# A change to a kernel

A Trainium2 kernel in raw Bass. Each change is traced through the code before it is run; then its result is given, and at the end why.

## The inputs

From the reference program:

~~~python
D_MODEL = 1024
BATCH = 1
SEQ = 256
DEPTH = 1
DEC_BATCH = 8
DEC_SEQ = 1
PAST_LEN = 2048
PAGE_SIZE = 128
N_META = 16
D_MIX = 2 * D_MODEL
D_SSM = D_MIX // 2
D_CONF = D_MIX - D_SSM
SSD_HEAD_DIM = 64
SSD_HEADS = D_SSM // SSD_HEAD_DIM
SSD_GROUPS = 2
SSD_STATE = 128
SSD_CONV = 4
SSD_CONV_DIM = D_SSM + 2 * SSD_GROUPS * SSD_STATE
CHUNK = 128
CONF_WIDTH = 31
N_EXPERTS = 32
TOP_K = 4
D_FF = D_MODEL
SWIGLU_LIMIT = 7.0
SWIGLU_ALPHA = 1.702
MOE_BLOCK = 128
EPS = 1e-5
D_IN_PROJ = D_SSM + SSD_CONV_DIM + SSD_HEADS + 2 * D_CONF
kernel_name = 'hymba_ssd_conformer_moe_step'
F32 = jnp.float32
~~~

The reference program's inputs, by name, type and shape:

~~~text
x_prompt: float32 [1, 256, 1024]
x_sample: float32 [8, 1, 1024]
state_ssm: float32 [1, 8, 16, 64, 128]
state_ssd_conv: float32 [1, 8, 3, 1536]
state_conf_conv: float32 [1, 8, 30, 1024]
meta_tokens: float32 [16, 1024]
g_mix: float32 [1, 1024]
w_in: float32 [1, 1024, 4624]
conv_ssd_w: float32 [1, 4, 1536]
conv_ssd_b: float32 [1, 1536]
dt_bias: float32 [1, 16]
a_log: float32 [1, 16]
d_skip: float32 [1, 16]
g_ssd_norm: float32 [1, 1024]
conv_conf_w: float32 [1, 31, 1024]
conv_conf_b: float32 [1, 1024]
ln_conf_g: float32 [1, 1024]
ln_conf_b: float32 [1, 1024]
w_out: float32 [1, 2048, 1024]
g_ffn: float32 [1, 1024]
w_router: float32 [1, 1024, 32]
b_router: float32 [1, 32]
w_gate: float32 [1, 32, 1024, 1024]
b_gate: float32 [1, 32, 1024]
w_up: float32 [1, 32, 1024, 1024]
b_up: float32 [1, 32, 1024]
w_down: float32 [1, 32, 1024, 1024]
b_down: float32 [1, 32, 1024]
g_final: float32 [1024]
~~~

## The kernel

This version passes the check below. Parts that the changes do not touch are left out, as marked.

~~~python
from contextlib import ExitStack
import concourse.bass as bass
from concourse import mybir
from concourse.alu_op_type import AluOpType as ALU
F32 = mybir.dt.float32
I32 = mybir.dt.int32
U32 = mybir.dt.uint32
ACT = mybir.ActivationFunctionType
AX = mybir.AxisListType.X
P = 128
D = 1024
KT = D // P
META, SEQ, NB = 16, 256, 8
TP = META + SEQ
T = TP + NB
TN = SEQ + NB
HEADS, HD, NST, GROUPS = 16, 64, 128, 2
HPG = HEADS // GROUPS
XBC = D + 2 * GROUPS * NST
XT_ = XBC // P
CW, SW = 31, 4
# ... lines 22 to 30 left out
X_TILE, Z_TILE, TILES = 2 * KT, 2 * KT + XT_, 3 * KT + XT_
NCH = TILES // 4
TILE_COLS = ([c + P * m for m in range(KT) for c in (COL_VAL, COL_GATE)] + [COL_X + P * m for m in range(XT_)]
             + [COL_Z + P * m for m in range(KT)])
VEC_PARTS = (("gmx", KT), ("gxb", XT_), ("gsn", KT), ("gcb", KT), ("glg", KT), ("glb", KT), ("gff", KT), ("gxw", SW * XT_),
             ("cw", KT * CW), ("wdt", KT * HEADS), ("wr", KT * NE), ("brt", NE), ("dtb", HEADS), ("aneg", HEADS), ("dsk", KT), ("gfi", KT))
# ... lines 37 to 40 left out
def build(nc, I, O):
    ctx = ExitStack()
    with ctx:
# ... lines 44 to 47 left out
        def view(t, off, *dims):
            n = 1
            for d in dims:
                n *= d
            a = t[:, off:off + n]
            if len(dims) == 1:
                return a
            names = "abc"[:len(dims)]
            return a.rearrange("p (" + " ".join(names) + ") -> p " + " ".join(names),
                               **dict(zip(names, dims)))
        def flat(ap):
            names = " ".join("abcd"[:len(ap.shape) - 1])
            return ap.rearrange(f"p {names} -> p ({names})")
        def bc(ap, axis, n):
            a = ap.unsqueeze(axis)
            s = list(a.shape)
            s[axis] = n
            return a.to_broadcast(s)
        PIECE = 2 * D
        NP = 12
        ring = sb("ring", NP * PIECE)
        extra = sb("extra", 4 * PIECE)
        acts = sb("acts", 16400)
        small = sb("small", 4000)
        ps = ctx.enter_context(nc.psum_tensor("ps", [P, 8, 512], F32))
        PAD = CW - 1 - META
        uT = view(acts, 0, KT, T)
        cbuf = view(acts, 2240, KT, PAD + TP)
        csmp = view(acts, 4528, KT, NB, CW)
        xa = view(acts, 6512, XT_, T)
        xsq = view(acts, 6512, KT, T)
        conv = view(acts, 9872, KT, TN)
        yT = view(acts, 11984, KT, TN)
        xT_in = view(acts, 14096, KT, T)
        accT = xT_in[:, :, META:T]
        ysq = view(acts, 0, KT, TN)
        csq = view(acts, 2240, KT, TN)
        zT = view(ring, 0, KT, TN)
# ... lines 86 to 91 stand in the diff
        dtx = view(ring, 5184, HEADS, HD)
        hT = view(ring, 6208, HEADS, HD)
        btok = view(ring, 7232, GROUPS, NST)
        hT2 = view(ring, 7616, HPG, HD)
        NST_IN = 4
        dtxb = [view(ring, 12288 + D * s, HEADS, HD) for s in range(NST_IN)]
        state = [view(ring, 8192 + D * s, HEADS, HD) for s in range(NST_IN)]
        so = [0]
        def sm(*dims):
            n = 1
            for d in dims:
                n *= d
# ... lines 104 to 106 left out
        ident, tri, tri_s, ones, mean_w = sm(P), sm(P), sm(P), sm(P), sm(P)
# ... lines 108 to 115 left out
        xw, cw = vec("gxw", SW, XT_), vec("cw", KT, CW)
# ... lines 117 to 120 left out
        acum = sm(2, HEADS)
# ... lines 122 to 125 left out
        xsmp, xsprod = sm(XT_, NB, SW), sm(XT_, NB, SW)
        xtail = sm(XT_, SW - 1 + NB)
# ... lines 128 to 133 left out
        cbm = flat(sgt)[:, 0:4 * P].rearrange("p (u t) -> p u t", u=4)
        dec_u = [dte[:, u, 0:HPG] for u in range(4)]
        cdec_u = [dtw[:, u, 0:HPG] for u in range(4)]
# ... lines 137 to 151 left out
        oe, ob, prior = view(acts, 1944, OVER), view(acts, 1968, OVER), view(acts, 1992, OVER)
        ole = view(acts, 2016, OVER, NE)
        SG = view(acts, D + 256, TN)
        S = view(acts, 9872, 3, CAP)
# ... lines 156 to 162 left out
        logit, top8 = view(acts, c0 + 204, 3, NE), view(acts, c0 + 300, 3, 8)
        topf, topw = view(acts, c0 + 324, 3, TOPK), view(acts, c0 + 336, 3, TOPK)
        eq, mask = view(acts, 4400, 3, TOPK, NE), view(acts, c0 + 476, 3, NE)
        tmp96 = view(acts, c0 + 572, 3, NE)
        cntf, nbo, cum = view(acts, c0 + 668, NE), view(acts, c0 + 700, NE), view(acts, c0 + 732, NE)
        oslot = view(acts, c0 + 1037, 3)
        topi = view(acts, c0 + 1040, 3, 8).bitcast(U32)
        zero32 = view(acts, c0 + 1073, NE)
        cnti = view(acts, c0 + 1111, NE + 2).bitcast(I32)
        rsum, nmax = view(acts, c0 + 1105, 3), view(acts, c0 + 1108, 3)
        yo = view(acts, 10928, KT, TN)
        fsq = view(acts, 6512, KT, TN)
# ... lines 175 to 181 stand in the diff
                 "xs_tr dtx_ready dtx_out sh_new sh_y sy_ready yg_ready ysq_ready yvar_mm yr_ready yn_ready "
                 "wo_y_landed wo_conf_landed wo_used wo_mm acc_ready h_tr hsq_ready hr_v hstd_ready xn_ready lg_mm nm_ready topexp "
                 "mask_ready gates_ready lgt_ready lt_mm pos_mm cnt_ready ht_done ht_ready xt_done xt_ready xg_out oh_ready "
                 "rows_zeroed rows_loaded xg_done sg_tr pick_done gp_ready sc_done gate_done g_ready hdn_ready "
                 "y_back p_ready acc_done s_ready rank_ready sg_ready sort_mm order_ready o_list sig_ready gate_used gate_half up_first piece_used o_tab f_ready f_out fsq_ready fss_mm frstd_ready iota_ready").split()
        ev = {n: sem(n) for n in names}
        landed = [sem(f"pair_landed{i}") for i in range(NP // 2)]
        win_landed = [sem(f"win_landed{i}") for i in range(5)]
        st_in = [sem(f"state_landed{s}") for s in range(NST_IN)]
        spread_in = [sem(f"spread_landed{s}") for s in range(NST_IN)]
        sh_out = [sem(f"state_out{s}") for s in range(NST_IN)]
        block = ctx.enter_context(nc.Block())
        WIN_BUF = (0, 1, 2, 3, 4, 0, 1, 2, 3)
        WIN_PLACE = ((extra, 0), (extra, 4096), (ring, 16384), (ring, 20480), (ring, 12288))
        def win(c):
            t, o = WIN_PLACE[WIN_BUF[c]]
            return view(t, o, KT, 512)
        def win_row(c):
            t, o = WIN_PLACE[WIN_BUF[c]]
# ... lines 201 to 207 stand in the diff
        def wout_row(q):
            return view(ring if q < 4 else extra, (16384 if q < 4 else 0) + (q % 4) * PIECE, PIECE)
        def piece(p):
            return view(ring, p * PIECE, 2, D)
        def pair_row(q):
            return view(ring, 2 * q * PIECE, 2 * PIECE)
        LAST_BANK = (6, 4, 2, 6)
        rowsum_d = nc.dram_tensor("row_sums", (2, HEADS, P), F32, kind="Internal").ap()
        dtx_d = nc.dram_tensor("dtx_rows", (NB, D), F32, kind="Internal").ap()
        expert_w = I["w_experts"]
        def expert_pair(e, q):
            return expert_w[bass.ds(e, 1), q].rearrange("o p n -> p (o n)")
        tok = [(0, P), (P, P), (2 * P, NB)]
        NR = CW - 1
        CONV_SETS = ((0, 1), (2, 3), (4, 5, 6, 7))
        ROUNDS = NR * len(CONV_SETS)
        UNIT_R = ((78, 79, 81), (81, 82, 84), (84, 85, 87), (87, 88, 90))
        @block.sync
        def _(sp):
            for h, e_ in enumerate(("x_lo", "x_hi")):
                sp.dma_start(flat(xT_in[:, 4 * h:4 * h + 4, :]), I["x_cm"][:, 4 * T * h:4 * T * (h + 1)]).then_inc(ev[e_], 16)
# ... lines 229 to 234 left out
            def load_state(b):
                sp.dma_start(flat(state[b % NST_IN]), I["state_t"][b]).then_inc(st_in[b % NST_IN], 16)
            load_win(0)
            sp.dma_start(flat(csmp), I["csmp_in"]).then_inc(ev["csmp_loaded"], 16)
            load_win(1)
            load_win(2)
            sp.dma_start(flat(xsmp), I["xsmp_in"]).then_inc(ev["xsmp_loaded"], 16)
            load_win(3)
            load_win(4)
            for c in range(5, NCH):
                sp.wait_ge(ev["win_done"], 4 * (c - 4))
                load_win(c)
                if c == 6:
                    sp.wait_ge(ev["rowsum_ready"], 1)
                    sp.dma_start(rowsum_d.rearrange("c h t -> h c t"), acT[0:HEADS]).then_inc(ev["rowsum_out"], 16)
                    sp.wait_ge(ev["rowsum_out"], 16)
                    sp.dma_start(view(ring, 8192, 4 * D), rowsum_d.rearrange("c h t -> (c h t)").partition_broadcast(P)
                                 ).then_inc(ev["rowsum_landed"], 16)
            sp.wait_ge(ev["win_done"], 4 * 6)
            load_wout(4, ev["wo_conf_landed"])
            load_wout(5, ev["wo_conf_landed"])
            sp.wait_ge(ev["win_done"], 4 * 7)
            load_wout(6, ev["wo_conf_landed"])
            load_wout(7, ev["wo_conf_landed"])
            sp.wait_ge(ev["win_done"], 4 * 8)
            load_wout(0, ev["wo_y_landed"])
            load_wout(1, ev["wo_y_landed"])
            sp.wait_ge(ev["win_done"], 4 * 9)
            load_wout(2, ev["wo_y_landed"])
            load_wout(3, ev["wo_y_landed"])
            def spread(b):
                sp.dma_start(flat(dtxb[b % NST_IN]), dtx_d[b].partition_broadcast(P)).then_inc(spread_in[b % NST_IN], 16)
# ... lines 267 to 270 left out
            sp.dma_start(O["ssm_p_t"], flat(hT)).then_inc(ev["hT_out"], 16)
            sp.wait_ge(ev["dtx_ready"], 1)
            sp.dma_start(dtx_d, flat(dtx[0:NB])).then_inc(ev["dtx_out"], 16)
# ... lines 274 to 276 left out
            for b in range(NB):
                sp.wait_ge(ev["sh_new"], b + 1)
                sp.dma_start(O["ssm_s_t"][b], flat(state[b % NST_IN])).then_inc(sh_out[b % NST_IN], 16)
# ... lines 280 to 324 left out
            for q in range(4):
                sp.wait_ge(ev["f_ready"], 2 * q + 2)
                sp.dma_start(O["y_t"][:, 2 * TN * q:2 * TN * (q + 1)], flat(yo[:, 2 * q:2 * q + 2, :])).then_inc(ev["f_out"], 16)
# ... lines 328 to 331 left out
        def _(g):
            for t, base, op in ((ident, 0, ALU.not_equal), (tri, 0, ALU.is_gt), (tri_s, 0, ALU.is_ge)):
# ... lines 334 to 337 left out
            for t, op in ((ident, ALU.not_equal), (tri, ALU.is_gt), (tri_s, ALU.is_ge)):
# ... lines 339 to 342 left out
            nc.gpsimd.memset(cbuf[:, :, 0:PAD], 0.0).then_inc(ev["consts"], 1)
# ... lines 344 to 355 left out
            for q in range(4):
                g.drain()
                nc.gpsimd.tensor_copy(eye4[32 * q:32 * q + NE, :], ident[32 * q:32 * q + NE, 32 * q:32 * q + NE])
# ... lines 359 to 365 left out
        def _(a):
            act = nc.scalar.activation
            a.dma_start(vecs, I["vecs"]).then_inc(ev["vec_loaded"], 16)
# ... lines 369 to 373 left out
            a.wait_ge(ev["x_lo"], 16)
            for m in range(4):
                act(xsq[:, m, :], xT_in[:, m, :], ACT.Square, scale=1.0 / 32).then_inc(ev["sq_a"], 1)
            a.wait_ge(ev["consts"], 1)
            a.wait_ge(ev["stat_mm"], 1)
            act(xrstd, ps[:, 6, 0:T], ACT.Ln, bias=eps_c)
            a.drain()
            act(xrstd, xrstd, ACT.Exp, scale=-0.5).then_inc(ev["xr_ready"], 1)
            tables(SIGMOID)
            a.wait_ge(ev["vec_loaded"], 16)
            def gate_out(m):
                a.wait_ge(ev["win_done"], 2 * m + 2)
                if m >= 2:
                    a.wait_ge(ev["glu_done"], m - 1)
                act(sgt[:, m % 2, :], ps[:, tile_bank(2 * m + 1), 0:T], ACT.Sigmoid).then_inc(ev["gsig_ready"], 1)
            def first_wide_tap(m):
                a.wait_ge(ev["glu_done"], m + 1)
                act(conv[:, m, 0:SEQ], cbuf[:, m, 0:SEQ], ACT.Identity, scale=cw[:, m, 0:1], bias=gcb[:, m:m + 1]
                    ).then_inc(ev["ctap_ready"], 1)
            gate_out(0)
            gate_out(1)
            first_wide_tap(0)
            first_wide_tap(1)
            tables(LN_EXP)
            a.wait_ge(ev["dt_v"], 1)
            act(dte, dta, ACT.Exp, scale=-1.0).then_inc(ev["dt_exp"], 1)
            act(aneg, aneg, ACT.Exp).then_inc(ev["dt_exp"], 1)
            a.wait_ge(ev["dt_v"], 2)
            act(dta, dtw, ACT.Ln).then_inc(ev["dt_exp"], 1)
            tables(SIGMOID)
            for m in range(2, KT):
# ... lines 405 to 413 stand in the diff
            act(dec[0:META, :], dec[0:META, :], ACT.Exp).then_inc(ev["meta_exp"], 1)
            decays(0)
            decays(1)
            a.dma_start(O["conf_s_t"], flat(csmp)).then_inc(ev["kept_out"], 16)
            a.dma_start(O["conf_p_t"], cbuf[:, :, PAD + TP - (CW - 1):PAD + TP]).then_inc(ev["kept_out"], 16)
            def narrow_first(x):
                b_ = tile_bank(X_TILE + x)
                a.wait_ge(ev["win_done"], X_TILE + x + 1)
                act(xtail[:, x, :], ps[:, b_, TP - (SW - 1):T], ACT.Copy)
                if x == 0:
                    a.wait_ge(ev["xsmp_loaded"], 16)
                act(xsmp[:, x, :, SW - 1], ps[:, b_, TP:T], ACT.Copy).then_inc(ev["xtail_out"], 1)
                act(xa[:, x, 0:TP], ps[:, b_, 0:TP], ACT.Identity, scale=xw[:, SW - 1, x:x + 1], bias=gxb[:, x:x + 1]
                    ).then_inc(ev["xtap_ready"], 1)
            def narrow_silu(x):
                a.wait_ge(ev["xconv_done"], x + 1)
                act(xa[:, x, 0:TP], xa[:, x, 0:TP], ACT.Silu).then_inc(ev["xa_ready"], 1)
# ... lines 431 to 436 stand in the diff
            a.wait_ge(ev["xtail_out"], XT_)
            a.dma_start(O["ssd_p_t"], flat(xtail)).then_inc(ev["kept_out"], 16)
            a.dma_start(O["ssd_s_t"], flat(xsmp)).then_inc(ev["kept_out"], 16)
            def z_tiles(first, last):
                for z in range(first, last):
                    a.wait_ge(ev["win_done"], Z_TILE + z + 1)
                    act(zT[:, z, :], ps[:, tile_bank(Z_TILE + z), 0:TN], ACT.Silu).then_inc(ev["z_out"], 1)
            a.wait_ge(ev["conv_done"], 1)
            z_tiles(0, 2)
            narrow_silu(XT_ - 2)
            narrow_silu(XT_ - 1)
            a.wait_ge(ev["xs_pre"], 1)
            act(xa[:, :, TP:T], xa[:, :, TP:T], ACT.Silu).then_inc(ev["xa_ready"], 1)
# ... lines 450 to 457 left out
            for h in range(2):
                a.wait_ge(ev["yg_ready"], h + 1)
                act(ysq[:, 4 * h:4 * h + 4, 0:SEQ], yT[:, 4 * h:4 * h + 4, 0:SEQ], ACT.Square, scale=1.0 / 32
                    ).then_inc(ev["ysq_ready"], 1)
            for h in range(2):
                a.wait_ge(ev["cent_ready"], h + 1)
                act(flat(csq[:, 4 * h:4 * h + 4, :]), flat(conv[:, 4 * h:4 * h + 4, :]), ACT.Square, scale=1.0 / 32
                    ).then_inc(ev["csq_ready"], 1)
            a.wait_ge(ev["yvar_mm"], 1)
            act(sgt[:, :, 0:SEQ], ps[:, 6, :].rearrange("p (g t) -> p g t", g=GROUPS), ACT.Ln, scale=2.0, bias=eps_c)
            a.drain()
            act(sgt[:, :, 0:SEQ], sgt[:, :, 0:SEQ], ACT.Exp, scale=-0.5).then_inc(ev["yr_ready"], 1)
            a.wait_ge(ev["var_mm"], 1)
            act(rstd3, ps[:, 1, 0:TN], ACT.Ln, bias=eps_c)
            a.drain()
            act(rstd3, rstd3, ACT.Exp, scale=-0.5).then_inc(ev["lr_ready"], 1)
            tables(SILU)
            for m in range(KT):
                a.wait_ge(ev["norm_ready"], m // 4 + 1)
                act(conv[:, m, :], conv[:, m, :], ACT.Silu, scale=glg[:, m:m + 1], bias=glb[:, m:m + 1]
# ... lines 478 to 480 left out
            act(ysq[:, :, SEQ:TN], yT[:, :, SEQ:TN], ACT.Square, scale=1.0 / 32).then_inc(ev["ysq_ready"], 1)
            a.wait_ge(ev["yvar_mm"], 2)
            act(sgt[:, :, SEQ:TN], ps[:, 7, 128:128 + 2 * NB].rearrange("p (g t) -> p g t", g=GROUPS), ACT.Ln, scale=2.0, bias=eps_c)
            a.drain()
            act(sgt[:, :, SEQ:TN], sgt[:, :, SEQ:TN], ACT.Exp, scale=-0.5).then_inc(ev["yr_ready"], 1)
            tables(SQRT)
            def token_major(m):
                a.wait_ge(ev["h_tr"], m + 1)
                act(xn[:, 0:2, P * m:P * (m + 1)], ps[:, 1 + m % 2, 0:2 * P].rearrange("p (j d) -> p j d", j=2), ACT.Copy)
                act(xn[0:NB, 2, P * m:P * (m + 1)], ps[0:NB, 1 + m % 2, 2 * P:3 * P], ACT.Copy).then_inc(ev["xn_ready"], 1)
            for m in range(KT):
                a.wait_ge(ev["acc_ready"], m + 1)
                act(hsq[:, m, :], accT[:, m, :], ACT.Square, scale=1.0 / 32).then_inc(ev["hsq_ready"], 1)
# ... lines 494 to 497 left out
            act(stat[:, 2, 0:2], ps[:, 3, 0:128].rearrange("p (j e) -> p j e", j=2)[:, :, NE], ACT.Sqrt, bias=eps_c)
            act(stat[0:NB, 2, 2:3], ps[0:NB, 3, 128 + NE:129 + NE], ACT.Sqrt, bias=eps_c[0:NB]).then_inc(ev["hstd_ready"], 1)
# ... lines 500 to 502 left out
            for j, (c, r) in enumerate(tok):
                act(topw[0:r, j, :], top8[0:r, j, 0:TOPK], ACT.Exp, bias=nmax[0:r, j:j + 1],
                    accum_out=rsum[0:r, j:j + 1])
                a.drain()
            act(stat[:, 3, 0:3], stat[:, 0, 0:3], ACT.Copy).then_inc(ev["topexp"], 1)
            tables(SIGMOID)
            def inputs_out(i2, b):
                a.wait_ge(ev["xg_done"], i2 + 1 + b)
                act(xg[:, 512 * b:512 * (b + 1)], ps[:, 4 + b, :], ACT.Copy).then_inc(ev["xg_out"], 1)
            def sigmoid(i2):
                for b in range(2):
                    a.wait_ge(ev["g_ready"], i2 + 1 + b)
                    act(sig[:, 512 * b:512 * (b + 1)], ge[:, 512 * b:512 * (b + 1)], ACT.Sigmoid, scale=ALPHA
                        ).then_inc(ev["sig_ready"], 1)
            def hidden_out(i2, b):
                a.wait_ge(ev["ht_done"], i2 + 1 + b)
                act(hT_e[:, 512 * b:512 * (b + 1)], ps[:, b, :], ACT.Copy).then_inc(ev["ht_ready"], 1)
            def output_out(n):
                a.wait_ge(ev["piece_used"], n * 8 + 8)
                for b in range(2):
                    act(ys[:, 512 * b:512 * (b + 1)], ps[:, 4 + b, :], ACT.Copy).then_inc(ev["y_back"], 1)
            def inputs_out_s(i2):
                a.wait_ge(ev["xg_done"], i2 + 2)
                act(xg[:, 0:256], ps[:, 4, 0:256], ACT.Copy).then_inc(ev["xg_out"], 2)
            def sigmoid_s(i2):
                a.wait_ge(ev["g_ready"], i2 + 2)
                act(sig[:, 0:256], ge[:, 0:256], ACT.Sigmoid, scale=ALPHA).then_inc(ev["sig_ready"], 2)
            def hidden_out_s(i2):
                a.wait_ge(ev["ht_done"], i2 + 2)
                act(hT_e[:, 0:256], ps[:, 0, 0:256], ACT.Copy).then_inc(ev["ht_ready"], 2)
            def output_out_s(n):
                a.wait_ge(ev["piece_used"], n * 8 + 8)
                act(ys[:, 0:256], ps[:, 4, 0:256], ACT.Copy).then_inc(ev["y_back"], 2)
            def gates_out(n):
                a.wait_ge(ev["pick_done"], n + 1)
                act(gp, ps[:, 7, 0:TN], ACT.Copy).then_inc(ev["gp_ready"], 1)
# ... lines 539 to 556 left out
            def final_squares(m):
                pair = (accT.rearrange("p (h m) t -> p m h t", h=2)[:, m], fsq.rearrange("p (h m) t -> p m h t", h=2)[:, m])
                act(pair[1], pair[0], ACT.Square, scale=1.0 / 32).then_inc(ev["fsq_ready"], 1)
# ... lines 560 to 574 left out
            act(frstd, ps[:, 0, 0:TN], ACT.Ln, bias=eps_c)
            a.drain()
            act(frstd, frstd, ACT.Exp, scale=-0.5).then_inc(ev["frstd_ready"], 1)
        @block.vector
        def _(v):
            V = nc.vector
            TT, TS, STT = V.tensor_tensor, V.tensor_scalar, V.scalar_tensor_tensor
            V.memset(dtt, 0.0)
            V.memset(dtd, 0.0)
            for b_ in (1, 3, 5):
                V.memset(ps[:, b_, :], 0.0)
            v.wait_ge(ev["x_hi"], 16)
            for m in range(4, KT):
                STT(xsq[:, m, :], xT_in[:, m, :], 1.0 / D, xT_in[:, m, :], ALU.mult, ALU.mult).then_inc(ev["sq_v"], 1)
            v.wait_ge(ev["vec_loaded"], 16)
            v.wait_ge(ev["xr_ready"], 1)
# ... lines 591 to 605 stand in the diff
                            ).then_inc(ev["tap_added"], 1)
            def glu(m):
                if m == 0:
                    v.wait_ge(ev["csmp_loaded"], 16)
                    v.wait_ge(ev["consts"], 1)
                v.wait_ge(ev["gsig_ready"], m + 1)
                val = ps[:, tile_bank(2 * m), :]
                TT(cbuf[:, m, PAD:PAD + TP], val[:, 0:TP], sgt[:, m % 2, 0:TP], ALU.mult)
                TT(csmp[:, m, :, CW - 1], val[:, TP:T], sgt[:, m % 2, TP:T], ALU.mult).then_inc(ev["glu_done"], 1)
            glu(0)
            glu(1)
            wide_conv(0, 4)
# ... lines 618 to 622 left out
            TT(dtt, dtt, bc(dtb, 1, 4), ALU.add)
# ... lines 624 to 649 left out
            STT(dta, dtt, -1.0, bc(aneg, 1, 4), ALU.mult, ALU.mult)
            TT(wr, wr, bc(gff, 2, NE), ALU.mult)
            v.drain()
            TT(decd[0:NB], bc(dta[0:NB, 2, :], 1, NB), bc(ident[0:NB, 0:NB], 2, HEADS), ALU.mult).then_inc(ev["dt_ready"], 1)
# ... lines 654 to 658 left out
            V.tensor_copy(acT[0:HEADS], ps[0:HEADS, 7, 192:448].rearrange("p (c t) -> p c t", c=2)).then_inc(ev["rowsum_ready"], 1)
            V.tensor_copy(acum, am[:, 0:2, :])
# ... lines 661 to 671 left out
            def exponents(u):
                c, g_ = u // 2, u % 2
                if u == 0:
                    v.wait_ge(ev["rowsum_landed"], 16)
                for k in range(HPG):
                    h = TS(Mh[u][:, k, :], Ce[u][:, k, :], acum[:, c, HPG * g_ + k:HPG * g_ + k + 1], 0.0, ALU.subtract, ALU.min)
                h.then_inc(ev["d_ready"], 1)
            exponents(0)
            exponents(1)
            v.drain()
            TT(cprod, csmp, bc(cw, 2, NB), ALU.mult)
            v.drain()
            V.tensor_reduce(conv[:, :, SEQ:TN], cprod, AX, ALU.add)
            v.drain()
            TT(conv[:, :, SEQ:TN], conv[:, :, SEQ:TN], bc(gcb, 2, NB), ALU.add).then_inc(ev["conv_done"], 1)
            def narrow_conv(x2, rounds):
                for s in range(1, SW):
                    for x in (x2, x2 + 1):
                        if s == 1:
                            v.wait_ge(ev["xtap_ready"], x + 1)
                        else:
                            v.wait_ge(ev["narrow_added"], 2 * x2 + 2 * (s - 2) + x - x2 + 1)
                        h = STT(xa[:, x, s:TP], ps[:, tile_bank(X_TILE + x), 0:TP - s], xw[:, SW - 1 - s, x:x + 1], xa[:, x, s:TP],
                                ALU.mult, ALU.add)
                        h.then_inc(ev["xconv_done" if s == SW - 1 else "narrow_added"], 1)
                    if s < SW - 1:
                        wide_conv(rounds[s - 1], rounds[s])
            wide_conv(49, 54)
            narrow_conv(0, (54, 56, 58))
            wide_conv(58, 60)
            narrow_conv(2, (60, 62, 63))
            narrow_conv(4, (63, 65, 66))
            narrow_conv(6, (66, 68, 69))
            narrow_conv(8, (69, 71, 72))
            narrow_conv(10, (72, 74, 75))
            v.wait_ge(ev["xtail_out"], XT_)
            TT(xsprod, xsmp, bc(xw.rearrange("p k m -> p m k"), 2, NB), ALU.mult)
            v.drain()
# ... lines 710 to 717 stand in the diff
                    TT(xdt[0:r, 8 * h:8 * h + 8, :], ps[0:r, 1 + h, :].rearrange("p (h d) -> p h d", h=HPG),
                       bc(dtt[0:r, g_, 8 * h:8 * h + 8], 2, HD), ALU.mult)
                V.tensor_copy(flat(btok[0:r]), ps[0:r, 5, 0:256]).then_inc(ev["xdt_ready"], 1)
# ... lines 721 to 738 stand in the diff
                V.tensor_copy(hT[:, 8 * g_:8 * g_ + 8, :], ps[:, 7 - g_, :].rearrange("p (h d) -> p h d", h=HPG)
                              ).then_inc(ev["hT_ready"], 1)
            rows_of_chunk(1, P, 0)
            unit_factors(1)
            wide_conv(76, 78)
            for u in range(4):
                c, g_ = u // 2, u % 2
                if u == 2:
                    rows_of_chunk(2, P, 1)
                v.drain()
                TT(xdec[:, 8 * g_:8 * g_ + 8, :], xdt[:, 8 * g_:8 * g_ + 8, :], bc(dec_u[u], 2, HD), ALU.mult
                   ).then_inc(ev["xdec_ready"], 1)
                TT(hT2, hT[:, 8 * g_:8 * g_ + 8, :], bc(cdec_u[u], 2, HD), ALU.mult).then_inc(ev["decay_done"], 1)
                wide_conv(UNIT_R[u][0], UNIT_R[u][1])
                if u < 2:
                    unit_factors(u + 2)
                v.wait_ge(ev["y_mm"], u + 1)
                for k in range(4):
                    m = 4 * g_ + k
                    h = STT(yT[:, m, c * P:(c + 1) * P], xa[:, m, META + c * P:META + (c + 1) * P], dsk[:, m:m + 1],
                            ps[:, 6 - 2 * g_, k * P:(k + 1) * P], ALU.mult, ALU.add)
                h.then_inc(ev["y_ready"], 1)
                v.wait_ge(ev["st_mm"], 3 + u)
                v.wait_ge(ev["decay_done"], u + 1)
                TT(hT[:, 8 * g_:8 * g_ + 8, :], hT2,
# ... lines 764 to 769 stand in the diff
                v.wait_ge(st_in[b % NST_IN], 16 * (b // NST_IN + 1))
                TT(s, s, bc(decb[:, b, :], 2, HD), ALU.mult)
                v.drain()
                v.wait_ge(spread_in[b % NST_IN], 16 * (b // NST_IN + 1))
                for g_ in range(GROUPS):
                    half = flat(s[:, 8 * g_:8 * g_ + 8, :])
                    h = STT(half, flat(dtxb[b % NST_IN][:, 8 * g_:8 * g_ + 8, :]), xa[:, KT + g_, TP + b:TP + b + 1], half, ALU.mult, ALU.add)
                h.then_inc(ev["sh_new"], 1)
            TT(sdt, xa[:, 0:KT, TP:T], bc(dsk, 2, NB), ALU.mult)
            v.wait_ge(ev["xs_tr"], 1)
            TT(dtx[0:NB], ps[0:NB, 1:3, :].rearrange("p a (h d) -> p (a h) d", d=HD), bc(dtt[0:NB, 2, :], 2, HD), ALU.mult
               ).then_inc(ev["dtx_ready"], 1)
            v.wait_ge(ev["z_out"], KT)
            v.drain()
            for h in range(2):
                TT(yT[:, 4 * h:4 * h + 4, 0:SEQ], yT[:, 4 * h:4 * h + 4, 0:SEQ], zT[:, 4 * h:4 * h + 4, 0:SEQ], ALU.mult
                   ).then_inc(ev["yg_ready"], 1)
            v.wait_ge(ev["mean_mm"], 1)
            for h in range(2):
                TT(conv[:, 4 * h:4 * h + 4, :], conv[:, 4 * h:4 * h + 4, :], bc(ps[:, 0, 0:TN], 1, 4), ALU.subtract
# ... lines 790 to 794 left out
            for h in range(2):
                TT(conv[:, 4 * h:4 * h + 4, :], conv[:, 4 * h:4 * h + 4, :], bc(rstd3, 1, 4), ALU.mult
                   ).then_inc(ev["norm_ready"], 1)
            for b in range(2, NB):
# ... lines 799 to 801 left out
                if b < 6:
                    for m in (2 * b - 4, 2 * b - 3):
                        STT(yT[:, m, 0:SEQ], yT[:, m, 0:SEQ], gsn[:, m:m + 1], sgt[:, m // 4, 0:SEQ], ALU.mult, ALU.mult)
            v.wait_ge(ev["sh_y"], NB)
            last = yT[:, :, SEQ:TN]
            TT(last, ps[:, 7, 0:KT * NB].rearrange("p (m b) -> p m b", m=KT), sdt, ALU.add).then_inc(ev["sy_ready"], 1)
            v.drain()
            TT(last, last, zT[:, :, SEQ:TN], ALU.mult).then_inc(ev["yg_ready"], 1)
            v.wait_ge(ev["yr_ready"], 2)
            TT(last.rearrange("p (g m) b -> p g m b", g=GROUPS), last.rearrange("p (g m) b -> p g m b", g=GROUPS),
               bc(sgt[:, :, SEQ:TN], 2, 4), ALU.mult)
            v.drain()
            TT(last, last, bc(gsn, 2, NB), ALU.mult).then_inc(ev["yn_ready"], 1)
# ... lines 815 to 845 left out
            TT(eq, bc(bc(iota_f[:, 0:NE], 1, TOPK), 1, 3), bc(topf, 3, NE), ALU.is_equal)
# ... lines 847 to 851 left out
            TT(topw, topw, bc(rsum, 2, TOPK), ALU.mult)
            v.drain()
            TT(eq, eq, bc(topw, 3, NE), ALU.mult)
# ... lines 855 to 907 left out
            def take_inputs(i2):
                for b in range(2):
                    v.wait_ge(ev["xt_done"], i2 + 1 + b)
                    TT(xT[:, 512 * b:512 * (b + 1)].rearrange("p (c h s) -> p c h s", c=4, h=2),
                       ps[:, 2 + b, :].rearrange("p (c h s) -> p c h s", c=4, h=2),
                       bc(gff.rearrange("p (h c) -> p c h", h=2), 3, HALF), ALU.mult).then_inc(ev["xt_ready"], 1)
            def take_inputs_s(i2):
                v.wait_ge(ev["xt_done"], i2 + 2)
                TT(xT[:, 0:256].rearrange("p (c q s) -> p c q s", c=2, q=4),
                   ps[:, 2, 0:256].rearrange("p (c q s) -> p c q s", c=2, q=4),
                   bc(gff.rearrange("p (q c) -> p c q", q=4), 3, QUAR), ALU.mult).then_inc(ev["xt_ready"], 2)
# ... lines 919 to 1008 left out
            with v.If(n_over > 0):
                TT(ole, bc(cum, 1, OVER), bc(iota_f[:, 0:OVER], 2, NE), ALU.is_le)
# ... lines 1011 to 1013 left out
                TT(ole, ole, bc(nbo, 1, OVER), ALU.mult)
# ... lines 1015 to 1017 left out
                TT(ole, bc(iota_f[:, 0:NE], 1, OVER), bc(oe, 2, NE), ALU.is_equal)
                v.drain()
                TT(ole, ole, bc(capr, 1, OVER), ALU.mult)
# ... lines 1021 to 1056 left out
        def _(pe):
            MM = nc.tensor.matmul
            def TR(out, in_):
                r = in_.shape[0]
                return nc.tensor.transpose(out, in_, ident[0:r, 0:r])
            pe.wait_ge(ev["consts"], 1)
            for m in (0, 4, 1, 5, 2, 6, 3, 7):
                pe.wait_ge(ev[("sq_a", "sq_v")[m // 4]], m % 4 + 1)
                h = MM(ps[:, 6, 0:T], ones, xsq[:, m, :], start=(m == 0), stop=(m == 7))
            h.then_inc(ev["stat_mm"], 1)
            def w_in_tiles(first, last):
                for j in range(first, last):
                    c, q = j // 4, j % 4
# ... lines 1070 to 1076 stand in the diff
                    elif j >= 6:
                        pe.wait_ge(ev["glu_done"], (j - 6) // 2 + 1)
                    lo = META if j >= Z_TILE else 0
                    for k in range(KT):
                        if j == 0:
                            pe.wait_ge(ev["uT_ready"], k + 1)
                        h = MM(ps[:, tile_bank(j), 0:T - lo], win(c)[:, k, P * q:P * (q + 1)], uT[:, k, lo:T],
                               start=(k == 0), stop=(k == KT - 1))
                    h.then_inc(ev["win_done"], 1)
            w_in_tiles(0, 4)
            for g_, (c, r) in enumerate(((META, P), (META + P, P), (TP, NB), (0, META))):
                for k in range(KT):
# ... lines 1089 to 1093 left out
            for c in range(2):
                MM(ps[:, 7, HEADS * c:HEADS * (c + 1)], tri, dta[:, c, :], start=True, stop=True)
            MM(ps[0:META, 7, 32:48], tri[0:META, 0:META], dta[0:META, 3, :], start=True, stop=True)
            MM(ps[0:META, 7, 48:64], ones[0:META, 0:META], dta[0:META, 3, :], start=True, stop=True)
            for c in range(2):
                MM(ps[0:HEADS, 7, 192 + P * c:192 + P * (c + 1)], dta[:, c, :], tri, start=True, stop=True)
            MM(ps[:, 7, 64:64 + NB * HEADS], ones[0:NB, :], flat(decd[0:NB]), start=True, stop=True).then_inc(ev["acum_mm"], 1)
            w_in_tiles(9, Z_TILE)
            def chunk_rows(n, c, r):
                pe.wait_ge(ev["xa_ready"], XT_)
                if n:
                    pe.wait_ge(ev["xdt_ready"], n)
                for m in range(KT):
                    TR(ps[0:r, 1 + m // 4, P * (m % 4):P * (m % 4 + 1)], xa[:, m, c:c + r])
                for g_ in range(GROUPS):
                    h = TR(ps[0:r, 5, P * g_:P * (g_ + 1)], xa[:, KT + g_, c:c + r])
                h.then_inc(ev["xtok_mm"], 1)
            def unit(u):
# ... lines 1112 to 1114 left out
                pe.wait_ge(ev["m_ready"], u + 1)
                pe.wait_ge(ev["hT_ready"], 4 + g_ if c else 3)
                if c:
                    pe.wait_ge(ev["y_ready"], u - 1)
                for k in range(0, HPG, 2):
                    half = [ps[64 * i_:64 * (i_ + 1), bank, P * (k // 2):P * (k // 2 + 1)] for i_ in range(2)]
                    for i_ in range(2):
                        MM(half[i_], xdt[:, 8 * g_ + k + i_, :], Mh[u][:, k + i_, :], start=True, stop=False, skip_group_check=True)
                    for i_ in range(2):
                        h = MM(half[i_], hT[:, 8 * g_ + k + i_, :], Ce[u][:, k + i_, :], start=False, stop=True, skip_group_check=True)
                h.then_inc(ev["y_mm"], 1)
                pe.wait_ge(ev["xdec_ready"], u + 1)
# ... lines 1127 to 1132 stand in the diff
            for u in range(4):
                c, g_ = u // 2, u % 2
                cs = META + c * P
                h = MM(ps[:, 4, P * u:P * (u + 1)], xa[:, KT + g_, cs:cs + P], xa[:, KT + 2 + g_, cs:cs + P], start=True, stop=True)
            h.then_inc(ev["cb_mm"], 1)
            w_in_tiles(Z_TILE + 3, Z_TILE + 4)
            pe.wait_ge(ev["xdt_ready"], 1)
            pe.wait_ge(ev["hT_ready"], 1)
            for g_ in range(GROUPS):
                MM(ps[:, 7 - g_, :], btok[0:META, g_, :], xdec[0:META, 8 * g_:8 * g_ + 8, :].rearrange("p h d -> p (h d)"),
# ... lines 1143 to 1155 stand in the diff
                for m in range(KT):
                    h = MM(ps[:, 7, NB * m + b:NB * m + b + 1], state[b % NST_IN][:, 2 * m:2 * m + 2, :].rearrange("p h d -> p (h d)"),
                           xa[:, KT + 2 + m // 4, TP + b:TP + b + 1], start=True, stop=True)
                h.then_inc(ev["sh_y"], 1)
            def conf_tiles(first, last):
                for m in range(first, last):
                    for k in range(KT):
                        if m == 0:
                            pe.wait_ge(ev["conf_ready"], k + 1)
                        h = MM(ps[:, m, 0:TN], wout(4 + k // 2)[:, k % 2, P * m:P * (m + 1)], conv[:, k, :],
                               start=(k == 0), stop=False, skip_group_check=True)
                return h
            pe.wait_ge(ev["xa_ready"], XT_ + 1)
            for m in range(KT):
                h = TR(ps[0:NB, 1 + m // 4, P * (m % 4):P * (m % 4 + 1)], xa[:, m, TP:T])
            h.then_inc(ev["xs_tr"], 1)
            pe.wait_ge(ev["z_out"], KT)
            pe.wait_ge(ev["conv_done"], 2)
            for m in range(KT):
                h = MM(ps[:, 0, 0:TN], mean_w, conv[:, m, :], start=(m == 0), stop=(m == KT - 1))
            h.then_inc(ev["mean_mm"], 1)
            for g_ in range(GROUPS):
                pe.wait_ge(ev["ysq_ready"], g_ + 1)
                for m in range(4):
                    h = MM(ps[:, 6, SEQ * g_:SEQ * (g_ + 1)], ones, ysq[:, 4 * g_ + m, 0:SEQ], start=(m == 0), stop=(m == 3))
# ... lines 1181 to 1196 left out
            for g_ in range(GROUPS):
                for m in range(4):
                    h = MM(ps[:, 7, 128 + NB * g_:128 + NB * (g_ + 1)], ones, ysq[:, 4 * g_ + m, SEQ:TN], start=(m == 0), stop=(m == 3))
# ... lines 1200 to 1206 left out
            def route_sums(m):
                pe.wait_ge(ev["hsq_ready"], m + 1)
                MM(ps[0:NE, 0, 0:TN], wr[:, m, :], accT[:, m, :], start=(m == 0), stop=(m == KT - 1), skip_group_check=True)
                return MM(ps[NE:2 * NE, 0, 0:TN], ones[:, 0:NE], hsq[:, m, :], start=(m == 0), stop=(m == KT - 1), skip_group_check=True)
# ... lines 1211 to 1216 left out
            for m in range(KT):
                for k in range(KT):
                    h = MM(ps[:, m, 0:TN], wout(k // 2)[:, k % 2, P * m:P * (m + 1)], yT[:, k, :],
                           start=False, stop=(k == KT - 1), skip_group_check=True)
# ... lines 1221 to 1257 left out
            def bias(bank, row):
                for h_, dst in enumerate(halves(bank)):
                    MM(dst, oh[row:row + NE, :], brow[row:row + NE, 512 * h_:512 * (h_ + 1)],
                       start=True, stop=False, skip_group_check=True)
            def piece_products(p, b, src, bank, fresh, i16):
                pe.wait_ge(landed[p // 2], i16)
                hs = []
                for k in range(2):
                    kk = 2 * (p % 4) + k
                    o = 512 * b + P * (kk % 4) + HALF * (kk // 4)
                    for h_, dst in enumerate(halves(bank + b)):
                        hs.append(MM(dst, src[:, o:o + HALF], piece(p)[:, k, 512 * h_:512 * (h_ + 1)],
                                     start=(fresh and kk == 0), stop=(kk == KT - 1), skip_group_check=True))
# ... lines 1271 to 1293 left out
            def bias_s(bank, row):
                for q, dst in enumerate(quarters(bank)):
                    MM(dst, oh[row:row + NE, 0:QUAR], brow[row:row + NE, 256 * q:256 * (q + 1)],
                       start=False, stop=False, skip_group_check=True)
            def piece_products_s(p, src, bank, fresh, i16):
                pe.wait_ge(landed[p // 2], i16)
                hs = []
                for k in range(2):
                    kk = 2 * (p % 4) + k
                    o = P * (kk % 2) + QUAR * (kk // 2)
                    for q, dst in enumerate(quarters(bank)):
                        hs.append(MM(dst, src[:, o:o + QUAR], piece(p)[:, k, 256 * q:256 * (q + 1)],
                                     start=(fresh and kk == 0), stop=(kk == KT - 1), skip_group_check=True))
# ... lines 1307 to 1335 left out
            for j, (c, r) in enumerate(tok):
                TR(ps[0:NE, 6, c:c + r], slotp[0:r, j, 1:NE + 1])
                MM(ps[32:32 + NE, 6, c:c + r], gates[0:r, j, 1:NE + 1], ident[0:r, 0:r], start=True, stop=True)
                for q in range(4):
                    h = MM(ps[QUAR * q:QUAR * q + NE, 7, c:c + r], gates[0:r, j, 1:NE + 1], ident[0:r, 0:r], start=True, stop=True)
            h.then_inc(ev["sg_tr"], 1)
            first = pe.value_load(cnti[0:1, 1:2], min_val=0, max_val=TN)
# ... lines 1343 to 1355 left out
            by_width(first, first_inputs)
# ... lines 1357 to 1373 left out
            def up_of(n, i16):
# ... lines 1375 to 1381 left out
                else:
                    bias(1, 64)
                    bias(3, 96)
# ... lines 1385 to 1437 left out
            def big_expert(i, count, then=None):
                pe.wait_ge(ev["oh_ready"], i + 1)
                pe.wait_ge(ev["xt_ready"], i * 2 + 2)
                bias(0, 64)
                bias(2, 96)
# ... lines 1443 to 1482 left out
            big_expert(0, first, find_order)
            small_expert(1, first, count_of(3))
# ... lines 1485 to 1501 left out
            with pe.If(n_over > 0):
                with pe.Fori(0, OVER) as j:
                    with pe.If(j < n_over):
# ... lines 1505 to 1509 left out
                        bias(0, 64)
                        bias(2, 96)
# ... lines 1512 to 1527 left out
_OUTS = {"y_t": (P, KT * TN), "ssm_p_t": (P, D), "ssd_p_t": (P, XT_ * (SW - 1 + NB)),
         "conf_p_t": (P, KT, CW - 1), "ssm_s_t": (NB, P, D), "ssd_s_t": (P, XT_ * NB * SW), "conf_s_t": (P, KT * NB * CW)}
# ... lines 1530 to 1532 left out
def kernel(**inputs):
# ... lines 1534 to 1543 left out
    vec = {"gmx": _channels(x["g_mix"][0]), "gxb": _channels(x["conv_ssd_b"][0]), "gsn": _channels(x["g_ssd_norm"][0]),
           "gcb": _channels(x["conv_conf_b"][0]), "glg": _channels(x["ln_conf_g"][0]), "glb": _channels(x["ln_conf_b"][0]),
           "gff": _channels(x["g_ffn"][0]), "gxw": _channels(x["conv_ssd_w"][0]).transpose(0, 2, 1),
           "cw": _channels(x["conv_conf_w"][0]), "wdt": w_in[:, COL_DT:COL_DT + HEADS].reshape(KT, P, HEADS).transpose(1, 0, 2),
# ... lines 1548 to 1572 left out
    y_p, y_s = y[None, 0:SEQ], y[SEQ:TN, None]
    ssm_p = got["ssm_p_t"].reshape(P, HEADS, HD).transpose(1, 2, 0)[None, None]
    ssd_p = got["ssd_p_t"].reshape(P, XT_, SW - 1 + NB)[:, :, 0:SW - 1].transpose(2, 1, 0).reshape(1, 1, SW - 1, XBC)
    conf_p = got["conf_p_t"].transpose(2, 1, 0).reshape(1, 1, CW - 1, D)
    ssm_s = got["ssm_s_t"].reshape(NB, P, HEADS, HD).transpose(0, 2, 3, 1)[None]
    ssd_s = got["ssd_s_t"].reshape(P, XT_, NB, SW)[..., 1:].transpose(2, 3, 1, 0).reshape(1, NB, SW - 1, XBC)
    conf_s = got["conf_s_t"].reshape(P, KT, NB, CW)[..., 1:].transpose(2, 3, 1, 0).reshape(1, NB, CW - 1, D)
    return tuple(_np.ascontiguousarray(a) for a in (y_p, y_s, ssm_p, ssd_p, conf_p, ssm_s, ssd_s, conf_s))
~~~

## The check

Each version is built for the chip and then run in the instruction-level simulator with its race detector on. The run must end, and the outputs must be finite and agree with the reference within bounds. A version can fail by a data race, a semaphore race, a deadlock, NaN or inf, wrong values, a read of memory that it has not written, or a refusal by the build. The simulator fills memory that was never written with NaN and refuses most reads of bytes that still belong to an earlier tile.

## Change 1, to the kernel above

~~~diff
--- before.py
+++ after.py
@@ -86,6 +86,8 @@
         cprod = view(ring, 0, KT, NB, CW)
         acT = view(ring, 2112, 2, P)
         Mh = [view(ring, at, HPG, P) for at in (2112, 3136, 12288, 13312)]
+        PE_TILE, PE_TAP, PE_TAPS = KT - 1, CW - 16, 16
+        diag = view(ring, 14336, PE_TAPS, P)
         Ce = [view(ring, 8192 + D * u, HPG, P) for u in range(4)]
         xdt = view(ring, 4160, HEADS, HD)
         xdec = view(ring, 5184, HEADS, HD)
@@ -175,7 +177,7 @@
         frstd = view(acts, 9872, TN)
         hsq = view(acts, 2240, KT, TN)
         lgT = view(acts, 5016, TN)
-        names = ("rowsum_ready rowsum_out rowsum_landed tap_added narrow_added decay_done consts x_lo x_hi vec_loaded sq_a sq_v stat_mm xr_ready uT_ready win_done gsig_ready glu_done csmp_loaded xsmp_loaded "
+        names = ("cbm_ready diag_ready taps_mm rowsum_ready rowsum_out rowsum_landed tap_added narrow_added decay_done consts x_lo x_hi vec_loaded sq_a sq_v stat_mm xr_ready uT_ready win_done gsig_ready glu_done csmp_loaded xsmp_loaded "
                  "dt_mm dt_v dt_exp dt_ready ctap_ready conv_done xtap_ready xtail_out xconv_done xs_pre xa_ready z_out "
                  "acum_mm meta_v meta_exp decb_ready xtok_mm xdt_ready cb_mm acb_mm d_ready e_ready ce_ready m_ready xdec_ready "
                  "y_mm st_mm y_ready hT_ready hT_out kept_out mean_mm cent_ready csq_ready var_mm lr_ready norm_ready conf_ready "
@@ -201,7 +203,7 @@
             return view(t, o, KT * 512)
         def tile_bank(j):
             if j >= Z_TILE:
-                return 4 + j - Z_TILE if j < Z_TILE + 2 else 3 * (j % 2)
+                return (4, 5, 0, 3, 0, 0, 0, 0)[j - Z_TILE]
             return j % 6
         def wout(q):
             return view(ring if q < 4 else extra, (16384 if q < 4 else 0) + (q % 4) * PIECE, 2, D)
@@ -405,9 +407,18 @@
                 gate_out(m)
                 first_wide_tap(m)
             def decays(u):
-                a.wait_ge(ev["d_ready"], u + 1)
-                act(flat(Mh[u]), flat(Mh[u]), ACT.Exp).then_inc(ev["e_ready"], 1)
-                act(flat(Ce[u]), flat(Ce[u]), ACT.Exp).then_inc(ev["ce_ready"], 1)
+                if u < 2:
+                    a.wait_ge(ev["d_ready"], u + 1)
+                    act(flat(Mh[u]), flat(Mh[u]), ACT.Exp)
+                else:
+                    for k in range(HPG):
+                        act(Mh[u][:, k, :], Ce[u][:, k, :], ACT.Relu, scale=-1.0, bias=acum[:, u // 2, HPG * (u % 2) + k:HPG * (u % 2) + k + 1])
+                    a.drain()
+                    act(flat(Mh[u]), flat(Mh[u]), ACT.Exp, scale=-1.0)
+                act(flat(Ce[u]), flat(Ce[u]), ACT.Exp)
+                a.drain()
+                act(dec_u[u], Mh[u][:, :, P - 1], ACT.Copy)
+                act(cdec_u[u], Ce[u][:, :, P - 1], ACT.Copy).then_inc(ev["ce_ready"], 1)
             tables(EXP)
             a.wait_ge(ev["meta_v"], 1)
             act(flat(decb), ps[:, 7, 64:64 + NB * HEADS], ACT.Exp).then_inc(ev["decb_ready"], 1)
@@ -431,6 +442,9 @@
             tables(SILU)
             for x in range(XT_):
                 narrow_first(x)
+                if x >= XT_ - PE_TAPS // 2:
+                    for j in (2 * (x - XT_) + PE_TAPS, 2 * (x - XT_) + PE_TAPS + 1):
+                        act(diag[:, j, :], ident, ACT.Identity, scale=cw[:, PE_TILE, PE_TAP + j:PE_TAP + j + 1]).then_inc(ev["diag_ready"], 1)
                 if x >= 3 and x % 2:
                     narrow_silu(x - 3)
                     narrow_silu(x - 2)
@@ -591,15 +605,17 @@
             for m in range(KT):
                 STT(uT[:, m, :], xT_in[:, m, :], gmx[:, m:m + 1], xrstd, ALU.mult, ALU.mult).then_inc(ev["uT_ready"], 1)
             tap_no = {}
+            def on_pe(m, k):
+                return m == PE_TILE and k >= PE_TAP
             for q_ in range(ROUNDS):
-                for m_ in CONV_SETS[q_ // NR]:
+                for m_ in [t for t in CONV_SETS[q_ // NR] if not on_pe(t, 1 + q_ % NR)]:
                     tap_no[m_, 1 + q_ % NR] = len(tap_no) + 1
             def wide_conv(first, last):
                 for q in range(first, last):
                     tiles, k = CONV_SETS[q // NR], 1 + q % NR
                     if k == 1:
                         v.wait_ge(ev["ctap_ready"], tiles[-1] + 1)
-                    for m in tiles:
+                    for m in [t for t in tiles if not on_pe(t, k)]:
                         if k > 1:
                             v.wait_ge(ev["tap_added"], tap_no[m, k - 1])
                         STT(conv[:, m, 0:SEQ], cbuf[:, m, k:k + SEQ], cw[:, m, k:k + 1], conv[:, m, 0:SEQ], ALU.mult, ALU.add
@@ -710,8 +726,6 @@
             V.tensor_reduce(xa[:, :, TP:T], xsprod, AX, ALU.add)
             v.drain()
             TT(xa[:, :, TP:T], xa[:, :, TP:T], bc(gxb, 2, NB), ALU.add).then_inc(ev["xs_pre"], 1)
-            exponents(2)
-            exponents(3)
             def rows_of_chunk(n, r, g_):
                 v.wait_ge(ev["xtok_mm"], n + 1)
                 for h in range(2):
@@ -721,18 +735,16 @@
             def unit_factors(u):
                 c, g_ = u // 2, u % 2
                 v.wait_ge(ev["ce_ready"], u + 1)
-                V.tensor_copy(dec_u[u], Mh[u][:, :, P - 1])
-                V.tensor_copy(cdec_u[u], Ce[u][:, :, P - 1])
-                v.drain()
-                TT(Mh[u], Mh[u], bc(cbm[:, u, :], 1, HPG), ALU.mult)
-                TT(Ce[u], Ce[u], bc(xa[:, 10 + g_, 16 + c * P:16 + (c + 1) * P], 1, HPG), ALU.mult).then_inc(ev["m_ready"], 1)
+                TT(Ce[u], Ce[u], bc(xa[:, 10 + g_, 16 + c * P:16 + (c + 1) * P], 1, HPG), ALU.mult)
+                v.wait_ge(ev["cbm_ready"], 1)
+                TT(Mh[u], Mh[u], bc(cbm[:, u, :], 1, HPG), ALU.mult).then_inc(ev["m_ready"], 1)
             wide_conv(75, 76)
             rows_of_chunk(0, META, 3)
             v.wait_ge(ev["meta_exp"], 1)
             v.drain()
             TT(xdec[0:META], xdt[0:META], bc(dec[0:META, :], 2, HD), ALU.mult).then_inc(ev["hT_ready"], 1)
             v.wait_ge(ev["cb_mm"], 1)
-            TT(cbm, ps[:, 4, :].rearrange("p (u t) -> p u t", u=4), bc(tri, 1, 4), ALU.mult)
+            TT(cbm, ps[:, 4, :].rearrange("p (u t) -> p u t", u=4), bc(tri, 1, 4), ALU.mult).then_inc(ev["cbm_ready"], 1)
             unit_factors(0)
             for g_ in range(GROUPS):
                 v.wait_ge(ev["st_mm"], g_ + 1)
@@ -764,6 +776,9 @@
                    ps[:, 7, :].rearrange("p (h d) -> p h d", h=HPG), ALU.add).then_inc(ev["hT_ready"], 1)
                 wide_conv(UNIT_R[u][1], UNIT_R[u][2])
             wide_conv(UNIT_R[3][2], ROUNDS)
+            v.wait_ge(ev["taps_mm"], 1)
+            v.wait_ge(ev["tap_added"], tap_no[PE_TILE, PE_TAP - 1])
+            TT(conv[:, PE_TILE, 0:SEQ], conv[:, PE_TILE, 0:SEQ], ps[:, 3, 0:SEQ], ALU.add)
             v.drain().then_inc(ev["conv_done"], 1)
             def decode(b):
                 s = state[b % NST_IN]
@@ -1070,7 +1085,7 @@
                     if q == 0:
                         pe.wait_ge(win_landed[WIN_BUF[c]], 16 * (c // 5 + 1))
                     if j >= Z_TILE + 4:
-                        pe.wait_ge(ev["z_out"], j - Z_TILE - 1)
+                        pe.wait_ge(ev["z_out"], 3 if j == Z_TILE + 4 else j - Z_TILE)
                     elif j >= X_TILE + 6:
                         x = j - 6 - X_TILE if j < Z_TILE else (6, 7, 8, 11)[j - Z_TILE]
                         pe.wait_ge(ev["xconv_done"], x + 1)
@@ -1127,6 +1142,14 @@
                 pe.wait_ge(ev["hT_ready"], 3 + u)
                 MM(ps[:, 7, :], btok[:, g_, :], xdec[:, 8 * g_:8 * g_ + 8, :].rearrange("p h d -> p (h d)"),
                    start=True, stop=True).then_inc(ev["st_mm"], 1)
+            def pe_taps(first, last):
+                if first == 0:
+                    pe.wait_ge(ev["z_out"], 4)
+                    pe.wait_ge(ev["diag_ready"], PE_TAPS)
+                for j in range(first, last):
+                    h = MM(ps[:, 3, 0:SEQ], diag[:, j, :], cbuf[:, PE_TILE, PE_TAP + j:PE_TAP + j + SEQ],
+                           start=(j == 0), stop=(j == PE_TAPS - 1), skip_group_check=True)
+                return h
             w_in_tiles(Z_TILE, Z_TILE + 3)
             pe.wait_ge(ev["z_out"], 2)
             chunk_rows(0, 0, META)
@@ -1143,13 +1166,17 @@
                    start=True, stop=True).then_inc(ev["st_mm"], 1)
             chunk_rows(1, META, P)
             w_in_tiles(Z_TILE + 4, Z_TILE + 5)
+            pe_taps(0, 5)
             unit(0)
             chunk_rows(2, META + P, P)
             w_in_tiles(Z_TILE + 5, Z_TILE + 6)
+            pe_taps(5, 9)
             unit(1)
             w_in_tiles(Z_TILE + 6, Z_TILE + 7)
+            pe_taps(9, 13)
             unit(2)
             w_in_tiles(Z_TILE + 7, Z_TILE + 8)
+            pe_taps(13, PE_TAPS).then_inc(ev["taps_mm"], 1)
             unit(3)
             def sample_y(b):
                 pe.wait_ge(ev["sh_new"], b + 1)
~~~

### Trace

1. The diff, hunk by hunk.
 - Layout: adds `PE_TILE`=7, `PE_TAP`=15, `PE_TAPS`=16 and `diag` at ring 14336..16384.
 - Names: adds `cbm_ready`, `diag_ready`, `taps_mm`.
 - `tile_bank`: z tiles 4..7 all go to bank 0.
 - `decays`: units 2 and 3 build `Mh` on ScalarE; `e_ready` is no longer raised; ScalarE writes `dec_u`, `cdec_u`.
 - Narrow loop: ScalarE writes `diag`.
 - `wide_conv`: VectorE skips tile 7, taps 15..30.
 - `exponents(2)` and `exponents(3)` go away.
 - `unit_factors`: loses two copies and a drain, swaps its products, waits on `cbm_ready`; `cbm` raises it.
 - Conv end: VectorE adds PSUM bank 3 into `conv` tile 7.
 - TensorE: new `z_out` thresholds, and `pe_taps` into bank 3 in four parts.

2. Does `diag` overlap live data? It fills ring 14336..16384 (16*128 = 2048). `Mh[2]` and `Mh[3]` end at 14336, so they touch without overlapping. Window buffer 4 is ring 12288..16384 and serves only chunk 4, tiles 16..19. The first diag write comes at x=4, after `narrow_first(4)` waits `win_done` for X_TILE+4+1 = 21 (12 x tiles and TILES=36 give X_TILE=16). Chunk 4 has been consumed at 20. `dtxb[2]` and `dtxb[3]` lie at 14336 and 15360, inside diag. Their data comes from `dtx_d`, whose DMA waits `dtx_ready`; VectorE raises that after `v.wait_ge(ev["taps_mm"], 1)` in program order. The lines that issue the first spreads are left out, but they need `dtx_d` filled, hence after every diag read. `wout(0)` begins at 16384, just past the end.

3. Who fills diag and does the count reach 16? For x=4, j = 2*(4-12)+16 = 0 and 1; for x=7, 6 and 7; for x=11, 14 and 15. Sixteen increments meet `pe.wait_ge(ev["diag_ready"], PE_TAPS)`. The tap index runs 15..30 of 31. `ident` was ordered for ScalarE by its `consts` wait, and `cw` by the `vec_loaded` wait. `Identity` with a [P,1] scale is already the form of `narrow_first`, and the Trainium skill's page on ScalarE puts identity in every table set.

4. Is the product right? With diag as the stationary operand, out[q,n] = sum over p of ident[p,q]*cw[p]*cbuf[p,n], that is cw[q]*cbuf[q,n]. The moving slices start at 15+j and the last is 30..286; PAD is 31-1-16 = 14 and PAD+TP = 286, so it ends exactly at the buffer. Column 15 is past the memset pad. The writer of the rest is `glu(7)`: TensorE at tile j=20 waits `glu_done` for (20-6)//2+1 = 8. Later reuse of those bytes as `csq` follows `mean_mm`, which TensorE issues after the taps.

5. Bank 3. Its last users are x tile 11 (tile 27, 27%6 = 3) and z tile 3. Z tile 3 waits `xconv_done` 12. `pe_taps(0, 5)` waits `z_out` 4, so z tile 3 is out. Between parts, TensorE writes bank 0 (z tiles), 1, 2 and 5 (chunk rows), 6 and 4 (units) and 7 (state). None clears bank 3's written bits, so start at j=0 and stop at j=15 frame one sum across 5+4+4+3 = 16 products. VectorE reads bank 3 after `taps_mm`, on the last product. The next printed bank-3 writer in that phase, `conf_tiles`, waits `conf_ready`, downstream of `conv_done`.

6. Bank 0. Z tile 2 goes there; tile 4 waits `z_out` 3, which means z 0..2 are out. Tiles 5, 6 and 7 wait 5, 6 and 7, each the evacuation of the tile before. `mean_mm` waits `z_out` 8. Every reuse follows its read.

7. Could the tighter thresholds make a cycle? Before unit(0), TensorE needs `z_out` 4; tile 3's `win_done` has been issued already, so ScalarE can reach it. Before unit(1) it needs 5, and tile 4 is computed before unit(0). Lines 450 to 457, with the later `z_tiles` and decays, are left out; the new `decays(2)` and `decays(3)` contain no wait, so they cannot hold ScalarE. VectorE's `unit_factors(2)` needs `ce_ready` 3 before it awaits `y_mm` 1, a relation the edit leaves alone. No printed edge closes a cycle.

8. `e_ready` is never raised now, and `d_ready` stops at 2. The printed waiters are `decays(0)` and `decays(1)` on `d_ready` 1 and 2; no printed line waits on `e_ready`. Any waiter in omitted lines cannot be judged.

9. Values and order in `decays(2)`. Relu(-Ce + acum) is -min(Ce-acum, 0); Exp with scale -1 restores exp(min(Ce-acum,0)). `acum` and the landed row sums precede VectorE's `d_ready`, which ScalarE waited for in `decays(0)`. A drain separates Relu from Exp, and another separates both Exp results from the column copies. `Mh[2]` overlaps window 4, whose readers ended at `win_done` 20, waited for by ScalarE long before.

10. `dec_u` and `cdec_u` move engine and, for units 0 and 1, earlier. They are parts of `dte` and `dtw`. Is VectorE still using those for dt? Its printed use ends in the softplus block before `dt_ready`, hence before `d_ready`. The increment of `ce_ready` sits on the last copy, and ScalarE's queue is strict FIFO, so VectorE's xdec and `hT2` products see both. `Ce[u]`'s last column is copied before VectorE overwrites it.

11. The removed drain in `unit_factors` also covered `cbm`, written by the same engine. The skill's page on VectorE warns that program order alone does not make such a read safe. `v.wait_ge(ev["cbm_ready"], 1)` stands directly before the `Mh` product and replaces it. For xdt into xdec and hT into hT2, the `v.drain()` at the top of the loop remains. `m_ready` now rides on the `Mh` product, issued after the `Ce` one, so it covers both.

12. Taps. `tap_no` and `wide_conv` use the same `on_pe` filter, so numbering and increments agree. Tile 7 takes k=0 on ScalarE, 1..14 on VectorE and 15..30 on TensorE: 31 in all. Round 74 is the first with only tiles 4, 5 and 6. The final add waits for `tap_no[7, 14]`, which exists, then a drain raises `conv_done` to 2 before `mean_mm` reads conv.

13. Weighing: the riskiest new access is diag in ring bytes shared with window 4 and `dtxb`, closed by `win_done` 21 on one side and `taps_mm` before `dtx_ready` on the other. Next is bank 3, closed by `z_out` 4 and `taps_mm`. The residual doubt is an omitted waiter on `e_ready`. The forecast is a pass.

Verdict before the run: it passes the check (chance of passing: 87 in 100).

### Result

The version passed the check. It also gave the right result on a Trainium2 chip.

## Why change 1 passed

A near version failed with a data race:

~~~text
RaceCondition: Single-core race (core 0)
READ(small) without proper synchronization with prior op WRITE(small) which is DVE instruction #303, but this READ is only synchronized with DVE instructions through #301.
Prior Instruction I-1381 : DVE TensorTensor wait:S[cb_mm]>=1 out=[dt.float32@small_set+1844:[[4000, 128], [1, 512]]] in=[dt.float32@ps_set+2048:[[4096, 128], [1, 512]], dt.float32@small_set+128:[[4000, 128], [0, 4], [1, 128]]] op=AluOpType.mult 
[cut]
~~~

From that version to this one:

~~~diff
--- before.py
+++ after.py
@@ -178,5 +178,5 @@
         hsq = view(acts, 2240, KT, TN)
         lgT = view(acts, 5016, TN)
-        names = ("diag_ready taps_mm rowsum_ready rowsum_out rowsum_landed tap_added narrow_added decay_done consts x_lo x_hi vec_loaded sq_a sq_v stat_mm xr_ready uT_ready win_done gsig_ready glu_done csmp_loaded xsmp_loaded "
+        names = ("cbm_ready diag_ready taps_mm rowsum_ready rowsum_out rowsum_landed tap_added narrow_added decay_done consts x_lo x_hi vec_loaded sq_a sq_v stat_mm xr_ready uT_ready win_done gsig_ready glu_done csmp_loaded xsmp_loaded "
                  "dt_mm dt_v dt_exp dt_ready ctap_ready conv_done xtap_ready xtail_out xconv_done xs_pre xa_ready z_out "
                  "acum_mm meta_v meta_exp decb_ready xtok_mm xdt_ready cb_mm acb_mm d_ready e_ready ce_ready m_ready xdec_ready "
@@ -736,6 +736,7 @@
                 c, g_ = u // 2, u % 2
                 v.wait_ge(ev["ce_ready"], u + 1)
-                TT(Mh[u], Mh[u], bc(cbm[:, u, :], 1, HPG), ALU.mult)
-                TT(Ce[u], Ce[u], bc(xa[:, 10 + g_, 16 + c * P:16 + (c + 1) * P], 1, HPG), ALU.mult).then_inc(ev["m_ready"], 1)
+                TT(Ce[u], Ce[u], bc(xa[:, 10 + g_, 16 + c * P:16 + (c + 1) * P], 1, HPG), ALU.mult)
+                v.wait_ge(ev["cbm_ready"], 1)
+                TT(Mh[u], Mh[u], bc(cbm[:, u, :], 1, HPG), ALU.mult).then_inc(ev["m_ready"], 1)
             wide_conv(75, 76)
             rows_of_chunk(0, META, 3)
@@ -744,5 +745,5 @@
             TT(xdec[0:META], xdt[0:META], bc(dec[0:META, :], 2, HD), ALU.mult).then_inc(ev["hT_ready"], 1)
             v.wait_ge(ev["cb_mm"], 1)
-            TT(cbm, ps[:, 4, :].rearrange("p (u t) -> p u t", u=4), bc(tri, 1, 4), ALU.mult)
+            TT(cbm, ps[:, 4, :].rearrange("p (u t) -> p u t", u=4), bc(tri, 1, 4), ALU.mult).then_inc(ev["cbm_ready"], 1)
             unit_factors(0)
             for g_ in range(GROUPS):
~~~

The easiest place to break is the VectorE pair around `cbm`. `TT(cbm, ...)` writes 512 columns of `small`, and `unit_factors(0)`, next in program order, reads `cbm[:, 0, :]` in the `Mh` product. In the starting kernel the `v.drain()` after the two column copies stood between them. This change moves those copies to ScalarE and removes the drain, so a wait or an explicit drain must take its place: here the `cbm` product raises `cbm_ready`, and `v.wait_ge(ev["cbm_ready"], 1)` stands directly before `TT(Mh[u], ...)`.

The near version had neither. Its message names the write: I-1381, DVE #303, waiting on `cb_mm`, output `small_set+1844` with 512 columns, which is the `cbm` product. The reader is cut off; it is likely the `Mh` product of unit 0, the first printed reader of `cbm`. That read was synchronized with DVE only through #301. The wait on `ce_ready` concerns ScalarE's work and does not cover this write. The deciding rule is on the Trainium skill's Vector engine page: program order does not make a same-engine read-after-write safe, and the race detector enforces it.

Other new accesses are ordered as well: `diag` by `diag_ready` reaching 16, bank 3 by `z_out` 4 and then `taps_mm`, and the later `dtxb` bytes by `dtx_ready`.

The trace in hindsight. The forecast was right. Step 11 decided it: it saw that the removed drain also covered `cbm` and named the wait that replaces it, exactly what the near version lacked. Step 10's "Its printed use ends in the softplus block" is wrong as worded: no printed VectorE line of that block names `dte` or `dtw`, and the rest of the block is left out, so their freedom there was a guess. Step 7 leaned on the unprinted later `z_tiles` and decays, and step 8 left a possible unprinted waiter on `e_ready`. The pass settles these for the simulator: the run ended without a race or a deadlock.

To carry over. When a change moves work to another engine and deletes a drain with it, list every earlier write on that engine which the drain also covered, and find the semaphore wait or remaining drain that now orders each later read.
